# A change to a kernel

A Trainium2 kernel in raw Bass. Each change is traced through the code before it is run; then its result is given, and at the end why.

## The inputs

From the reference program:

~~~python
D_MODEL = 1024
BATCH = 1
SEQ = 512
DEPTH = 2
D_MIX = D_MODEL
CHUNK = 128
A_GROUPS = 4
A_WIDTH = D_MIX // 4
A_HEAD = A_WIDTH // A_GROUPS
B_GROUPS = 4
B_WIDTH = D_MIX // 4
CONV_W = 3
C_HEADS = 4
C_WIDTH = D_MIX // 2
C_HEAD = C_WIDTH // C_HEADS
ROPE_BASE = 10000.0
D_PROJ = 2 * A_WIDTH + 3 * B_WIDTH + 4 * C_WIDTH
D_FF = 2816
MACARON = 0.5
EPS = 1e-6
N_EVEN = (DEPTH + 1) // 2
N_ODD = DEPTH // 2
POOL_DIM = D_MODEL // 2
POOL_WINDOWS = (2, 4, 8, 16)
N_POOL_GROUPS = len(POOL_WINDOWS)
POOL_GROUP_DIM = POOL_DIM // N_POOL_GROUPS
MLA_HEADS = 8
QK_NOPE_DIM = 64
QK_ROPE_DIM = 32
QK_DIM = QK_NOPE_DIM + QK_ROPE_DIM
V_HEAD_DIM = 64
Q_LORA_RANK = 256
KV_LORA_RANK = 128
Q_BLOCK = 128
EVEN_IN_DIM = POOL_DIM + Q_LORA_RANK + KV_LORA_RANK + QK_ROPE_DIM
EVEN_MIX_DIM = POOL_DIM + MLA_HEADS * V_HEAD_DIM
LRU_WIDTH = D_MODEL
LRU_HEADS = 4
LRU_HEAD_DIM = LRU_WIDTH // LRU_HEADS
CONV_WIDTH = 4
LRU_C = 8.0
MEM_TOKENS = 256
MEM_HEADS = 4
RMS_EPS = 1e-6
def setup_inputs(seed=0):
    out = dict(first_inputs(seed))
    for name, value in second_inputs(seed + 1).items():
        if name != "x":
            out[name + "_2"] = value
    return out
def setup_inputs(seed=0):
    import zlib
    import numpy as np
    out = dict(_drawn_inputs(seed))
    spreads = {}
    factors = {'ev_norm_2': 4.138,
     'ev_pool_scale_2': 4.693,
     'ev_q_norm_2': 8.0,
     'ev_kv_norm_2': 8.0,
     'od_norm_2': 4.72,
     'od_b_rgate_2': 8.0,
     'od_b_igate_2': 8.0,
     'xa_norm_x_2': 8.0,
     'xa_norm_mem_2': 8.0,
     'ffn_norm_2': 3.138,
     'final_norm_2': 2.792}
    for name, (base, spread) in spreads.items():
        noise = np.random.default_rng([zlib.crc32(name.encode()), seed]).standard_normal(out[name].shape)
        drawn = base * np.exp(spread * noise) if base else spread * noise
        out[name] = __import__('jax').numpy.asarray(drawn.astype(out[name].dtype))
    for name, factor in factors.items():
        out[name] = (out[name] * factor).astype(out[name].dtype)
    return out
~~~

## The kernel

This version passes the check below. Parts that the changes do not touch are left out, as marked.

~~~python
from contextlib import ExitStack
import numpy as np
import concourse.bass as bass
from concourse import mybir
F32 = mybir.dt.float32
F32R = mybir.dt.float32r
I32 = mybir.dt.int32
ALU = mybir.AluOpType
ACT = mybir.ActivationFunctionType
AX = mybir.AxisListType
P = 128
SEQ = 512
D = 1024
KD = D // P
NB = SEQ // P
# ... lines 16 to 22 left out
MEM = 256
# ... lines 24 to 27 left out
MLA_HEADS = 8
# ... lines 29 to 31 left out
XH = 4
# ... lines 33 to 39 left out
M2_STAGE = 6
# ... lines 41 to 45 left out
    at = 0
# ... lines 47 to 52 left out
    at = 0
# ... lines 54 to 92 left out
U = unit_order()
# ... lines 94 to 102 left out
    "m2_tensor": "fsum kvsum qsum kv_up q_up pool_up",
# ... lines 104 to 122 left out
    def tick(self, name, *event, by=1):
        of = SEMAPHORE.get(name, name)
        self.counts[of] = self.counts.get(of, 0) + by
        self.values[(name, *event)] = self.counts[of]
        return self.handle(of), by
    def at(self, name, *event):
        return self.handle(SEMAPHORE.get(name, name)), self.known[(name, *event)] if self.known else 1
class Memory:
    def __init__(self, nc, ctx):
# ... lines 132 to 140 left out
        self.sq, self.xs, self.sd = sb("sq", SEQ), sb("xs", SEQ), sb("sd", SEQ)
        self.ones, self.ident = sb("ones", P, side="right"), sb("ident", P, side="right")
        self.epsilons, self.later = sb("epsilons", P, side="right"), sb("later", P, side="right")
# ... lines 144 to 146 left out
        self.bank = [ctx.enter_context(nc.psum_tensor(f"bank{n}", [P, 512], F32)) for n in range(8)]
# ... lines 148 to 150 left out
        self.m2 = self.mixer2_tiles()
        self.xa = [self.memory_tiles(a) for a in range(2)]
        self.m3 = self.mixer3_tiles()
    def sb(self, name, cols, dt=F32, side="left"):
# ... lines 155 to 157 left out
        for name, cols, dt in table:
# ... lines 159 to 170 left out
    def mixer1_tiles(self, l):
        return self.scoped(f"m1{l}", [
            ("yh", KD * SEQ, F32R), ("yl", KD * SEQ, F32R), ("ct", SEQ, F32), ("sn", SEQ, F32),
            ("dk", C_HEADS * SEQ, F32), ("ws", 4 * P, F32), ("bs", 2 * P, F32), ("kr", SEQ, F32), ("qr", SEQ, F32),
# ... lines 175 to 178 left out
    def mixer2_tiles(self):
        outer = self.stack
        with ExitStack() as st:
            self.stack = st
            out = self.scoped("m2", [("yh", KD * SEQ, F32R), ("yl", KD * SEQ, F32R)])
            out |= self.group("m2", [
                ("below_ub2", 6 * SEQ, F32), ("ub2", 2 * SEQ, F32), ("below_rot", 6 * SEQ, F32), ("rot", 2 * SEQ, F32),
                ("Q", MLA_HEADS * SEQ, F32), ("K", MLA_HEADS * SEQ, F32),
                ("V", NB * SEQ, F32)])
            out |= self.scoped("m2", [("ch2", SEQ, F32R), ("cl2", SEQ, F32R)])
            out |= self.group("m2", [
                ("pr0", 10 * P, F32), ("pr1", 10 * P, F32), ("pt", 10 * P, F32), ("ub0", SEQ + 16, F32), ("ub1", SEQ + 16, F32),
# ... lines 191 to 196 left out
    def memory_tiles(self, a):
        return self.scoped(f"xa{a}", [
# ... lines 199 to 202 left out
            ("mx0", NB, F32), ("mx1", NB, F32), ("sums0", NB, F32), ("sums1", NB, F32), ("pt", 2 * SEQ, F32),
# ... lines 204 to 216 left out
def seq(t, k, n=SEQ):
    return t[:, k * n:(k + 1) * n]
# ... lines 219 to 227 left out
            return lambda m: M.lc(l, "next", m)
    name, at = {6: ("xax", 0), 7: ("ffn", 0), 8: ("od", 0), 9: ("xax", 8), 10: ("ffn", 8), 11: ("final2", 0)}[i]
    return lambda m: M.rc(name, at + m)
LENS = [SEQ - P * i for i in range(NB)]
OFFS = [sum(LENS[:i]) for i in range(NB)]
# ... lines 233 to 239 stand in the diff
def score_part(bank, i, a=0, b=None):
    at = SCORE_AT[i][1]
    return bank[SCORE_AT[i][0]][:, at + a:at + (WIDE[i] if b is None else b)]
def tensor_program(pe, S, M):
    bank = M.bank
# ... lines 245 to 254 left out
    def part(key, out, pairs, which, first, last, arrive=None):
        u = U[key]
# ... lines 257 to 268 left out
    def unit(key, out, pairs, first=True, last=True, arrive=None):
        u = U[key]
        hi, lo = M.whi[u % SLOTS], M.wlo[u % SLOTS]
        pe.wait_ge(*S.at("hi", u))
        for k, (h, l) in enumerate(pairs):
# ... lines 274 to 278 left out
        for k, (h, l) in enumerate(pairs):
# ... lines 280 to 282 left out
    def high(key, out, arrive=None):
        hi = M.whi[U[key] % SLOTS]
        pe.wait_ge(*S.at("hi", U[key]))
# ... lines 286 to 290 left out
    def low(key, out):
        lo = M.wlo[U[key] % SLOTS]
        pe.wait_ge(*S.at("lo", U[key]))
        for k in range(KD):
            mm = pe.matmul(out, seq(lo, k, P), gx[k][0], start=False, stop=k == KD - 1)
        mm.then_inc(*S.tick("used", U[key]))
    def project(key, out, i=None):
        unit(key, out, gx, arrive=[("gx", i - 1, k) for k in range(KD)] if i is not None else None)
    def product3(out, u, cols, h, l, first, last):
        hi, lo = M.whi[u % SLOTS], M.wlo[u % SLOTS]
        pe.matmul(out, hi[:, cols], h, start=first, stop=False)
        pe.matmul(out, hi[:, cols], l, start=False, stop=False)
        return pe.matmul(out, lo[:, cols], h, start=False, stop=last)
# ... lines 304 to 333 left out
        i, T = F_STAGE[f], M.f[f]
# ... lines 335 to 344 left out
        i, T = M1_STAGE[l], M.m1[l]
# ... lines 346 to 414 left out
    def mixer2():
        T = M.m2
# ... lines 417 to 420 left out
        sums = claim(6, "Rn_root")
# ... lines 422 to 435 left out
        for pair in range(MLA_HEADS // 2):
# ... lines 437 to 449 left out
        for half in range(2):
# ... lines 451 to 539 left out
        for which in ((6, 3), (7,)):
# ... lines 541 to 546 left out
        i, T = XA_STAGE[a], M.xa[a]
# ... lines 548 to 642 left out
        T = M.m3
# ... lines 644 to 679 left out
def scalar_program(act, S, M, T_in):
    bank = M.bank
# ... lines 682 to 689 left out
    def ahead(key):
        split_hi(U[key] + AHEAD)
# ... lines 692 to 695 left out
    def residual(i, keys):
        per, gain = len(keys) // KD, gain_after(M, i)
        if i == M2_STAGE - 1:
            act.wait_ge(*S.at("hidden", 3, KF - 1))
            act.dma_start(M.m2["rsin"][:, :].bitcast(I32), T_in["pos"]).then_inc(*S.tick("pos2", by=16))
        for m in range(KD):
# ... lines 702 to 704 left out
            if i == M2_STAGE - 1 and m == 2:
                for name in ("rsin", "rcos"):
                    act.wait_ge(*S.at("angle", name))
                    act.activation(M.m2[name][:, :], M.m2[name][:, :], ACT.Sin).then_inc(*S.tick("sin", name))
# ... lines 709 to 711 left out
            if i < F_STAGE[5]:
                act.activation(seq(M.gxh, m), seq(M.x, m), ACT.Copy, scale=gain(m)).then_inc(*S.tick("gxh", i, m))
            if i == M2_STAGE - 1:
                act.wait_ge(*S.at("acc2", m - 1))
                act.activation(M.sd[:, :], seq(M.x, m), ACT.Square, scale=M.rc("final1", m)).then_inc(*S.tick("sq2", m))
    def fresh():
        act.wait_ge(*S.at("rcol"))
        for m in range(KD):
            act.wait_ge(*S.at(f"x_tile{m}"))
            act.activation(seq(M.gxh, m), seq(M.x, m), ACT.Copy, scale=M.rc("first", m)).then_inc(
# ... lines 722 to 730 left out
        i, T = F_STAGE[f], M.f[f]
# ... lines 732 to 741 left out
    def mixer1(l):
        i, T = M1_STAGE[l], M.m1[l]
        act.wait_ge(*S.at("gx", i - 1, KD - 1))
        for t, src in ((T["ct"], T_in["cos"]), (T["sn"], T_in["sin"]), (T["dk"], T_in["decay"]),
                       (T["ws"], T_in["ws"][l]), (T["bs"], T_in["bs"][l])):
            act.dma_start(t[:, :], src).then_inc(*S.tick("tables", l, by=16))
# ... lines 748 to 758 left out
        for n in range(2):
            act.wait_ge(*S.at("var", l, n))
            act.activation((T["kr"], T["qr"])[n][:, :], bank[4 + n][:, :], ACT.Sqrt, bias=EPS, scale=1.0 / 64).then_inc(
                *S.tick("vroot", l, n))
        def head_root(h):
# ... lines 764 to 766 left out
            act.activation(T["inv"][:, :], bank[4][:, :], ACT.Sqrt, bias=EPS, scale=1.0 / P).then_inc(
                *S.tick("hroot", l, h))
        for h in range(C_HEADS):
            ahead(("m1", l, 4 + 4 * h))
            if h:
                head_root(h - 1)
            ahead(("m1", l, 5 + 4 * h))
            ahead(("m1", l, 6 + 4 * h))
# ... lines 775 to 777 left out
            act.activation(T["vtok"][:, :], bank[4][:, :], ACT.Copy).then_inc(*S.tick("vtok", l, h))
            ahead(("m1", l, 7 + 4 * h))
# ... lines 780 to 788 left out
        for j in range(2):
            act.wait_ge(*S.at("gturn", l, j))
            act.activation(seq(T["vtg"], j), bank[6 + j][:, :], ACT.Copy).then_inc(*S.tick("vtg", l, j))
        for n in range(20, 26):
            ahead(("m1", l, n))
        residual(i, [("o1", l, m) for m in range(KD)])
    def mixer2():
        T = M.m2
        act.wait_ge(*S.at("gx", M2_STAGE - 1, KD - 1))
        act.dma_start(T["inv"][:, :], T_in["invcnt"]).then_inc(*S.tick("inv2", by=16))
        ahead(("m2", 0))
        act.wait_ge(*S.at("fsum"))
        act.wait_ge(*S.at("acc", M2_STAGE - 1, KD - 1))
        act.activation(M.sq[:, :], bank[6][:, :], ACT.Sqrt, bias=EPS * EPS, scale=1.0 / D).then_inc(*S.tick("Rn_root"))
        root(M2_STAGE)
        ahead(("m2", 2))
        act.wait_ge(*S.at("c", 2))
        act.activation(T["ub0"][:, 0:SEQ], seq(T["Q"], 6), ACT.Square).then_inc(*S.tick("csq2", 2))
        ahead(("m2", 3))
        for j in range(2):
            act.wait_ge(*S.at("c", j))
            act.activation(T[f"ub{1 + j}"][:, 0:SEQ], seq(T["Q"], 4 + j), ACT.Square).then_inc(*S.tick("csq2", j))
        act.wait_ge(*S.at("kvsum"))
        act.activation(seq(T["Q"], 0), bank[7][:, :], ACT.Sqrt, bias=EPS, scale=1.0 / P).then_inc(*S.tick("kvroot"))
        ahead(("m2", 1))
        act.wait_ge(*S.at("cn", 2))
        act.activation(T["ch2"][:, :], seq(T["Q"], 6), ACT.Copy).then_inc(*S.tick("ch", 2))
        act.wait_ge(*S.at("qsum"))
        act.activation(seq(T["Q"], 1), bank[7][:, :], ACT.Sqrt, bias=EPS, scale=0.5 / P).then_inc(*S.tick("qroot"))
        ahead(("m2", 4))
        for j in range(2):
            act.wait_ge(*S.at("cn", j))
            act.activation(T[f"ch{j}"], seq(T["Q"], 4 + j), ACT.Copy).then_inc(*S.tick("ch", j))
        ahead(("kvup",))
        for pair in range(MLA_HEADS // 2):
            act.wait_ge(*S.at("kv_up", pair))
            act.activation(T["K"][0:64, 2 * pair * SEQ:(2 * pair + 1) * SEQ], bank[h_bank(pair)][0:64, :],
                           ACT.Copy).then_inc(*S.tick("knope", pair))
# ... lines 827 to 835 stand in the diff
            act.activation(seq(T["yh"], j), M.sd[:, :], ACT.Copy).then_inc(*S.tick("pooled_hi", j))
        def pool_hi(j):
# ... lines 838 to 854 stand in the diff
                    act.wait_ge(*S.at("q_up", half, 2) if e == 0 else S.at("used", U[("qup", half)]))
# ... lines 856 to 908 stand in the diff
            keep_values(h)
        load_memory(0)
        residual(M2_STAGE, [("o2", m) if m > 1 else None for m in range(KD)])
    def load_memory(a):
        act.dma_start(M.xa[a]["mem"][:, :].rearrange("p (k t) -> p k t", k=KD),
                      T_in["memT"].rearrange("(k p) t -> p k t", p=P)).then_inc(*S.tick("mem", a, by=16))
    def memory(a):
        i, T = XA_STAGE[a], M.xa[a]
        scale = (D // XH) ** -0.5
        def both(kind, h):
            for j in range(2):
                ahead((kind, a, h, j))
        def keep_values(h):
# ... lines 922 to 924 left out
            act.activation(T[f"Vh{h % 2}"][:, :], bank[6][:, :], ACT.Copy).then_inc(*S.tick("Vh", a, h))
        def exponentials(h):
            n = h % 2
            if h > 1:
                act.wait_ge(*S.at("turn3", a, h - 2, 1))
            for s in range(2):
                act.wait_ge(*S.at("mx3", a, h, s))
                for e in range(2):
                    m = 2 * s + e
                    act.activation(seq(T[f"pr{n}"], m, MEM), seq(bank[4 + s], e, MEM), ACT.Exp,
                                   bias=T[f"mx{n}"][:, m:m + 1], scale=scale,
                                   accum_out=T[f"sums{n}"][:, m:m + 1]).then_inc(*S.tick("exp3", a, h, m))
        def turned(h):
            if h:
                act.wait_ge(*S.at("pv3", a, h - 1, 1))
            for s in range(2):
                act.wait_ge(*S.at("turn3", a, h, s))
                act.activation(seq(T["pt"], s), bank[6 + s][:, :], ACT.Copy).then_inc(*S.tick("pt3", a, h, s))
        ahead(("xq", a, 0, 0))
        root(i)
        ahead(("xq", a, 0, 1))
        both("xq", 1)
        act.wait_ge(*S.at("msum", a))
        act.wait_ge(*S.at("rstd", i))
        act.activation(M.sd[:, 0:MEM], bank[7][:, 0:MEM], ACT.Sqrt, bias=EPS, scale=1.0 / D).then_inc(*S.tick("mroot", a))
# ... lines 950 to 953 left out
        exponentials(0)
# ... lines 955 to 957 left out
        exponentials(1)
        turned(0)
        both("xq", 3)
        turned(1)
        both("xk", 2)
        both("xk", 3)
        exponentials(2)
        both("xv", 2)
        exponentials(3)
        keep_values(2)
        turned(2)
        both("xv", 3)
        keep_values(3)
        ahead(("xo", a, 0))
        turned(3)
        residual(i, [("xo", a, m) if m else None for m in range(KD)])
    def mixer3():
        T = M.m3
        root(M3_STAGE)
        act.wait_ge(*S.at("gx", M3_STAGE - 1, KD - 1))
        act.dma_start(T["pos"][:, :], T_in["pos"]).then_inc(*S.tick("pos3", by=16))
        act.wait_ge(*S.at("lam", "ready"))
        act.activation(T["lt"][:, 0:8], T["lt"][:, 0:8], ACT.Exp, scale=-1.0).then_inc(*S.tick("lam_exp"))
        def conv_hi(h, j):
            act.wait_ge(*S.at("cv3", h, j, 2))
            if h > 1:
                act.wait_ge(*S.at("used", U[("m3w", h - 2)]))
            act.activation(seq(T[f"xh{h % 2}"], j), seq(T[f"xc{h % 2}"], j), ACT.Copy).then_inc(*S.tick("xh", h, j))
        def recurrence(h):
            n = h % 2
            act.wait_ge(*S.at("used", U[("m3w", h)]))
# ... lines 989 to 991 left out
            for j in range(2):
                act.activation(seq(T["rr"], j), bank[4 + j][:, :], ACT.Sigmoid,
                               bias=T["hc"][:, 2 * n + j:2 * n + j + 1]).then_inc(*S.tick("sig", h, j))
            for j in range(2):
                act.activation(seq(T["ii"], j), bank[6 + j][:, :], ACT.Sigmoid,
                               bias=T["hc"][:, 4 + 2 * n + j:5 + 2 * n + j]).then_inc(*S.tick("sig", h, 2 + j))
# ... lines 998 to 1002 left out
            for j in range(2):
                act.activation(seq(T["aa"], j), seq(T["rr"], j), ACT.Exp, scale=-1.0).then_inc(*S.tick("decayed", h, j))
# ... lines 1005 to 1015 left out
        for h in (0, 2):
# ... lines 1017 to 1028 left out
            ahead(("m3w", h + 1))
            ahead(("m3g", h + 1, 0))
            ahead(("m3g", h + 1, 1))
# ... lines 1032 to 1035 left out
    for m in range(0, KD, 2):
        act.dma_start(seq(M.x, m), T_in["xT"][m * P:(m + 1) * P, :]).then_inc(*S.tick(f"x_tile{m}", by=16))
    for l in range(DEPTH):
        act.dma_start(M.lcols[l][:, :], T_in["lcols"][l]).then_inc(*S.tick("lcols", by=16))
# ... lines 1040 to 1051 left out
    act.wait_ge(*S.at("rstd", 11))
    act.activation(M.sd[:, 0:NB], bank[7][:, 0:NB], ACT.Sqrt, bias=EPS, scale=1.0 / D).then_inc(*S.tick("root", 12))
    for m in range(0, KD, 2):
        act.wait_ge(*S.at("xo", m))
        act.dma_start(T_in["outT"][m * P:(m + 1) * P, :], seq(M.x, m)).then_inc(*S.tick("out_act", by=16))
# ... lines 1057 to 1065 left out
def bank_plan():
# ... lines 1067 to 1085 left out
    out["c", 2], out["c", 0], out["c", 1], out["rk"] = ring.many(4)
    out["ub", 0], out["ub", 1], out["ub", 2], out["ub", 3] = 4, 7, 3, 7
    for pair in range(MLA_HEADS // 2):
        out["knope", pair] = ring.next()
    for half in range(2):
# ... lines 1091 to 1097 stand in the diff
            ffn(4)
            residual(F_STAGE[4])
            for h in (0, 2):
                for e in range(2):
                    out["xp", h + e, 0], out["xp", h + e, 1] = ring.many(2)
# ... lines 1103 to 1114 left out
def h_bank(h):
    return BANK["knope", h]
def p_bank(j):
    return BANK["pool", j]
def q_bank(half, e):
    return BANK["q", half, e]
def vector_program(dve, S, M):
    bank = M.bank
    def at_bank(*key):
        return bank[BANK[key]]
    def rstd(i):
        dve.wait_ge(*S.at("root", i))
        dve.reciprocal(M.R[:, :], M.sd[:, :]).then_inc(*S.tick("rstd", i))
    def used(*key):
        return S.at("used", U[key])
    def scale_x(m):
        dve.scalar_tensor_tensor(seq(M.x, m), seq(M.x, m), M.rc("final1", m), M.R[:, :], ALU.mult, ALU.mult).then_inc(
            *S.tick("x_scaled", m))
    def rope_angles():
        T = M.m2
# ... lines 1135 to 1144 left out
        dve.tensor_scalar(whole, angle, 1.0 / TWO_PI, 12582912.0, ALU.mult, ALU.add).then_inc(*S.tick("angle", 2))
        dve.wait_ge(*S.at("angle", 2))
        dve.tensor_scalar(whole, whole, -12582912.0, None, ALU.add).then_inc(*S.tick("angle", 3))
        for n, part in enumerate((p1, p2, p3)):
            dve.wait_ge(*S.at("angle", 3 + n))
            dve.scalar_tensor_tensor(angle, whole, -part, angle, ALU.mult, ALU.add).then_inc(*S.tick("angle", 4 + n))
        dve.wait_ge(*S.at("angle", 6))
        dve.tensor_scalar(rsin, angle, 3.141592, -3.141592, ALU.min, ALU.max).then_inc(*S.tick("angle", "rsin"))
        dve.tensor_scalar(angle, angle, float(np.pi / 2), None, ALU.add).then_inc(*S.tick("angle", 7))
# ... lines 1154 to 1156 left out
        dve.tensor_tensor(angle, angle, whole, ALU.add).then_inc(*S.tick("angle", 9))
        dve.wait_ge(*S.at("angle", 9))
        dve.tensor_scalar(angle, angle, 3.141592, -3.141592, ALU.min, ALU.max).then_inc(*S.tick("angle", "rcos"))
    def residual(i, last, scale):
        gain = gain_after(M, i)
        dve.wait_ge(*(S.at("y2", KD - 1) if i == M2_STAGE else S.at("sum", i)))
        dve.memset(M.acc[:, :], 0.0).then_inc(*S.tick("acc", i, -1))
        if i == M2_STAGE - 1:
# ... lines 1165 to 1172 stand in the diff
                dve.wait_ge(*S.at("sin", "rsin"))
                dve.tensor_scalar(M.m2["rsin"][:, :], M.m2["rsin"][:, :], M.rc("sign"), None, ALU.mult).then_inc(
                    *S.tick("rope_table"))
            dve.wait_ge(*used(*last(m)))
            dve.wait_ge(*S.at("acc", i, m - 1))
            if i == M2_STAGE - 1:
                dve.wait_ge(*S.at("acc2", m - 1))
            if i == M2_STAGE:
                dve.wait_ge(*S.at("x_scaled", m))
            elif i:
# ... lines 1183 to 1185 left out
            dve.scalar_tensor_tensor(seq(M.x, m), at_bank("xs", i, m)[:, :], scale, seq(M.x, m), ALU.mult,
                                     ALU.add).then_inc(*S.tick("xs", i, m))
            if i == F_STAGE[5]:
                if m < KD - 1:
                    dve.wait_ge(*S.at("sq", i, m))
                    dve.tensor_tensor(M.acc[:, :], M.acc[:, :], M.sq[:, :], ALU.add).then_inc(*S.tick("acc", i, m))
# ... lines 1192 to 1196 left out
            dve.tensor_tensor(M.acc[:, :], M.acc[:, :], M.sq[:, :], ALU.add).then_inc(*S.tick("acc", i, m))
            if i == M2_STAGE - 1:
                dve.wait_ge(*S.at("acc2", m - 1))
                dve.wait_ge(*S.at("sq2", m))
                dve.tensor_tensor(M.R[:, :], M.R[:, :], M.sd[:, :], ALU.add).then_inc(*S.tick("acc2", m))
    def fresh():
# ... lines 1203 to 1207 left out
        for m in range(1, KD):
# ... lines 1209 to 1211 left out
            dve.tensor_tensor(M.acc[:, :], M.acc[:, :], M.squares[m][:, :],
                              ALU.add).then_inc(*S.tick("acc", -1, m))
    def ffn(f):
        i, T = F_STAGE[f], M.f[f]
        for m in range(KF):
            if m == 0:
                rstd(i)
                dve.wait_ge(*S.at("rstd", i))
# ... lines 1220 to 1236 left out
    def mixer1(l):
        i, T = M1_STAGE[l], M.m1[l]
        def split(src, tile):
            dve.tensor_scalar(seq(T["yh"], tile), src, 1.0, None, ALU.mult).then_inc(*S.tick("y1h", l, tile))
            dve.wait_ge(*S.at("y1h", l, tile))
            dve.tensor_tensor(seq(T["yl"], tile), src, seq(T["yh"], tile).bitcast(F32), ALU.subtract).then_inc(
# ... lines 1243 to 1246 left out
        dve.scalar_tensor_tensor(T["centring"][:, :], M.ones[:, :], -1.0 / P, M.ident[:, :], ALU.mult, ALU.add).then_inc(
            *S.tick("centring", l))
        dve.memset(T["z"][:, 0:2], 0.0).then_inc(*S.tick("z0", l))
        for j in range(4):
            if j == 0:
                rstd(i)
                dve.wait_ge(*S.at("rstd", i))
# ... lines 1254 to 1265 left out
            if j == 2:
                for n in range(2):
                    dve.wait_ge(*S.at("mean", l, n))
                    dve.scalar_tensor_tensor(seq(T["vg"], n), bank[4 + n][:, :], -1.0 / 64, seq(T["vg"], n), ALU.mult,
                                             ALU.add).then_inc(*S.tick("centred", l, n))
# ... lines 1271 to 1288 left out
        def rotate(h, e, out):
# ... lines 1290 to 1300 left out
            dve.tensor_tensor(out[:, :], out[:, :], T["t1"][:, :], ALU.add).then_inc(*S.tick("rope", l, h, e))
        dve.wait_ge(*S.at("rot_table", l))
        for h in range(C_HEADS):
# ... lines 1304 to 1319 left out
            for n, (b, o) in enumerate(((5, 0), (6, 0), (7, 0), (7, 256))):
# ... lines 1321 to 1329 left out
        for j in range(2):
            dve.wait_ge(*S.at("gmix", l, j))
            bias = seq(T["bs"], j, P)[:, None, :].to_broadcast([P, NB, P])
# ... lines 1333 to 1335 left out
            dve.tensor_tensor(T["ga"][:, :].rearrange("p (n t) -> p n t", n=NB),
                              bank[4 + j][:, :].rearrange("p (n t) -> p n t", n=NB), bias, ALU.add).then_inc(
# ... lines 1338 to 1344 left out
        for j in range(2):
# ... lines 1346 to 1357 left out
            for n in (1, 2):
                dve.wait_ge(*S.at("cv", l, j, n - 1))
                dve.scalar_tensor_tensor(cg[:, :], z[:, n:n + SEQ], M.lc(l, "conv", 2 * n + j), cg[:, :], ALU.mult,
                                         ALU.add).then_inc(*S.tick("cv", l, j, n))
# ... lines 1362 to 1369 left out
    def mixer2():
        T = M.m2
        tmp, Rn, pooled = M.xs, M.sq, M.sd
        dve.wait_ge(*S.at("Rn_root"))
        dve.reciprocal(Rn[:, :], Rn[:, :]).then_inc(*S.tick("Rn"))
        dve.wait_ge(*used("m2", 0))
# ... lines 1376 to 1381 stand in the diff
            dve.wait_ge(*S.at("csq2", j))
        dve.tensor_tensor(T["ub1"][:, 0:SEQ], T["ub1"][:, 0:SEQ], T["ub2"][:, 0:SEQ], ALU.add).then_inc(*S.tick("cadd"))
        rest = seq(T["Q"], 0)
        dve.wait_ge(*S.at("kvroot"))
        dve.reciprocal(rest, rest).then_inc(*S.tick("kv_rstd"))
        dve.wait_ge(*S.at("kv_rstd"))
        dve.scalar_tensor_tensor(seq(T["Q"], 6), seq(T["Q"], 6), M.rc("kvn"), rest, ALU.mult, ALU.mult).then_inc(
            *S.tick("cn", 2))
        def latent_lo(j):
            dve.wait_ge(*S.at("ch", j))
            out, hi = (T["cl2"][:, :], T["ch2"][:, :]) if j == 2 else (T[f"cl{j}"], T[f"ch{j}"])
            dve.tensor_tensor(out, seq(T["Q"], 4 + j), hi.bitcast(F32), ALU.subtract).then_inc(*S.tick("latent", j))
        rk = seq(T["Q"], 7)
        dve.wait_ge(*used("m2", 1))
        dve.tensor_tensor(rk, bank[BANK["rk"]][:, :], Rn[:, :], ALU.mult).then_inc(*S.tick("rk"))
        latent_lo(2)
        rest = seq(T["Q"], 1)
        dve.wait_ge(*S.at("qroot"))
        dve.reciprocal(rest, rest).then_inc(*S.tick("q_rstd"))
        dve.wait_ge(*S.at("q_rstd"))
        for j in range(2):
            dve.scalar_tensor_tensor(seq(T["Q"], 4 + j), seq(T["Q"], 4 + j), M.rc("qn", j), rest, ALU.mult,
# ... lines 1404 to 1410 stand in the diff
        dve.tensor_tensor(tmp[64:96, :], rk[96:P, :], T["rsin"][96:P, :], ALU.mult).then_inc(*S.tick("rk_s"))
# ... lines 1412 to 1421 stand in the diff
        def pool_in(j):
            dve.wait_ge(*used("m2", 4 + j))
            dve.wait_ge(*(S.at("pool_in", j - 1) if j else S.at("pads")))
# ... lines 1425 to 1438 stand in the diff
            if j == 0:
                dve.wait_ge(*S.at("inv2"))
            dve.tensor_tensor(T["first"][:, :], src[:, 16:32], seq(T["inv"], j, 16), ALU.mult).then_inc(
                *S.tick("win", j, "head"))
            dve.wait_ge(*S.at("win", j, "head"))
            dve.tensor_tensor(pooled[:, 0:16], T["first"][:, :], T["ub0"][:, 16:32], ALU.subtract).then_inc(
                *S.tick("pool_in", j))
        def pooled_lo(j):
            dve.wait_ge(*S.at("pooled_hi", j))
            dve.tensor_tensor(seq(T["yl"], j), pooled[:, :], seq(T["yh"], j).bitcast(F32), ALU.subtract).then_inc(
                *S.tick("pooled", j))
        def pool_lo(j):
            dve.wait_ge(*S.at("pool_hi", j))
            dve.scalar_tensor_tensor(seq(T["yl"], j), bank[p_bank(j)][:, :], M.rc("pool", j),
                                     seq(T["yh"], j).bitcast(F32), ALU.mult, ALU.subtract).then_inc(
# ... lines 1454 to 1461 stand in the diff
            dve.tensor_tensor(tmp[:, :], bank[q_bank(half, 1)][:, :], T["rsin"][:, :], ALU.mult).then_inc(
# ... lines 1463 to 1471 stand in the diff
        def maxima(h):
            n = h % 2
            mx = T[f"mx{n}"]
            def top(i, masked):
# ... lines 1476 to 1482 stand in the diff
            pair = bank[1][:, 2 * P:].rearrange("p (a t) -> p a t", a=2)
            dve.tensor_tensor(pair, pair, M.later[:, None, :].to_broadcast([P, 2, P]), ALU.add).then_inc(
                *S.tick("mask2", h, 0))
            dve.wait_ge(*S.at("mx2_raw", h, 3))
# ... lines 1487 to 1493 stand in the diff
            dve.wait_ge(*S.at("mx2_raw", h, 1))
            dve.tensor_scalar(mx[:, 0:3], mx[:, 0:3], -scale, None, ALU.mult).then_inc(*S.tick("mx2", h, 0))
        def normalise(h):
            n = h % 2
            dve.wait_ge(*S.at("exp2", h, 1))
            dve.reciprocal(T[f"sums{n}"][:, :], T[f"sums{n}"][:, :]).then_inc(*S.tick("recip2", h))
            dve.wait_ge(*S.at("recip2", h))
            for i in SCORE_ORDER:
                rows = T[f"pr{h % 2}"][:, ROW_AT[i]:ROW_AT[i] + WIDE[i]]
                dve.tensor_scalar(rows, rows, T[f"sums{n}"][:, i:i + 1], None, ALU.mult).then_inc(*S.tick("pn2", h, i))
        def keep_pair(pair):
            tile = 4 + pair
            dve.wait_ge(*S.at("yf", 2 * pair + 1))
# ... lines 1507 to 1510 left out
        maxima(0)
        normalise(0)
        maxima(1)
        normalise(1)
# ... lines 1515 to 1520 stand in the diff
        maxima(3)
        normalise(3)
# ... lines 1523 to 1528 stand in the diff
        maxima(5)
        normalise(5)
        pool_in(3)
        pool_lo(0)
        maxima(6)
        windows(3)
# ... lines 1535 to 1545 stand in the diff
    def memory(a):
        i, T = XA_STAGE[a], M.xa[a]
        scale = (D // XH) ** -0.5
        rstd(i)
        dve.wait_ge(*S.at("mem", a))
        half = KD * MEM // 2
        for n in range(2):
            part = T["mem"][:, n * half:(n + 1) * half]
            dve.tensor_tensor(T[f"pr{n}"][:, :], part, part, ALU.mult).then_inc(*S.tick("msq", a, n))
        sq = T["pr0"]
        dve.wait_ge(*S.at("msq", a, 1))
        dve.tensor_tensor(sq[:, :], sq[:, :], T["pr1"][:, :], ALU.add).then_inc(*S.tick("msq", a, 2))
        dve.wait_ge(*S.at("msq", a, 2))
        dve.tensor_tensor(sq[:, 0:512], sq[:, 0:512], sq[:, 512:1024], ALU.add).then_inc(*S.tick("msq", a, 3))
        dve.wait_ge(*S.at("msq", a, 3))
        dve.wait_ge(*S.at("sum", i))
        dve.tensor_tensor(M.acc[:, 0:MEM], sq[:, 0:MEM], sq[:, MEM:2 * MEM], ALU.add).then_inc(*S.tick("macc", a))
# ... lines 1563 to 1570 left out
        def queries(h):
            for j in range(2):
# ... lines 1573 to 1575 left out
                dve.wait_ge(*S.at("rstd", i))
# ... lines 1577 to 1592 left out
        def maxima(h):
            n = h % 2
            for s in range(2):
                c = slice(2 * s, 2 * s + 2)
                dve.wait_ge(*S.at("score3", a, h, s))
                dve.tensor_reduce(T[f"mx{n}"][:, c], bank[4 + s][:, :].rearrange("p (a t) -> p a t", a=2), AX.X,
                                  ALU.max).then_inc(*S.tick("mx3_raw", a, h, s))
                dve.wait_ge(*S.at("mx3_raw", a, h, s))
                dve.tensor_scalar(T[f"mx{n}"][:, c], T[f"mx{n}"][:, c], -scale, None, ALU.mult).then_inc(
                    *S.tick("mx3", a, h, s))
        def normalise(h):
            n = h % 2
            dve.wait_ge(*S.at("exp3", a, h, NB - 1))
            dve.reciprocal(T[f"sums{n}"][:, :], T[f"sums{n}"][:, :]).then_inc(*S.tick("recip3", a, h))
            dve.wait_ge(*S.at("recip3", a, h))
            for m in range(NB):
                rows = seq(T[f"pr{n}"], m, MEM)
                dve.tensor_scalar(rows, rows, T[f"sums{n}"][:, m:m + 1], None, ALU.mult).then_inc(
# ... lines 1611 to 1652 left out
    def mixer3():
        T = M.m3
# ... lines 1655 to 1662 left out
        dve.tensor_scalar(w, e, 2.0, None, ALU.add).then_inc(*S.tick("lam", 2))
# ... lines 1664 to 1671 left out
        for n in (15, 13, 11, 9, 7, 5, 3):
            dve.wait_ge(*S.at("series", n + 2, 1))
            dve.tensor_scalar(hc[:, :], hc[:, :], 1.0 / n, None, ALU.add).then_inc(*S.tick("series", n, 0))
# ... lines 1675 to 1690 left out
        def x_tile(h, j):
# ... lines 1692 to 1702 left out
            for k in range(3):
                if k:
                    dve.wait_ge(*S.at("cv3", h, j, k - 1))
                dve.scalar_tensor_tensor(c, xp[:, 2 + k:2 + k + SEQ], col("cw", 8 * (k + 1)), c, ALU.mult,
                                         ALU.add).then_inc(*S.tick("cv3", h, j, k))
# ... lines 1708 to 1712 left out
        def recurrence(h):
            n = h % 2
            for j in range(2):
# ... lines 1716 to 1718 left out
                dve.scalar_tensor_tensor(seq(T["rr"], j), seq(T["rr"], j), sp8[:, h * 2 + j:h * 2 + j + 1], cut[:, :],
                                         ALU.mult, ALU.add).then_inc(*S.tick("la", h, j))
# ... lines 1721 to 1742 left out
            for j in range(2):
                dve.wait_ge(*S.at("drive", h, j))
                dve.wait_ge(*S.at("decayed", h, j))
                dve.tensor_tensor_scan(seq(T["t"], j), seq(T["aa"], j), seq(T["uu"], j), 0.0, ALU.mult,
                                       ALU.add).then_inc(*S.tick("scan", h, j))
# ... lines 1748 to 1800 left out
    dve.reciprocal(M.sd[:, NB:2 * NB], M.sd[:, 0:NB]).then_inc(*S.tick("rstd", 12))
    dve.wait_ge(*S.at("rstd", 12))
# ... lines 1803 to 1810 left out
def pool_program(pool, S, M):
# ... lines 1812 to 1818 left out
    pool.memset(M.later[:, :], 0.0).then_inc(*S.tick("fill", "later"))
    pool.wait_ge(*S.at("fill", "later"))
    pool.affine_select(out=M.later[:, :], in_=M.later[:, :], compare_op=ALU.is_ge, fill=NEG, base=0,
                       pattern=[[-1, P]], channel_multiplier=1).then_inc(*S.tick("masks", "later"))
# ... lines 1823 to 1826 left out
        pool.wait_ge(*S.at("hi", u))
        pool.tensor_tensor(M.wlo[r][:, :], M.raw[r][:, :], M.whi[r][:, :].bitcast(F32), ALU.subtract).then_inc(
            *S.tick("lo", u))
def sync_program(sp, S, M, T_in):
# ... lines 1831 to 1841 stand in the diff
    sp.wait_ge(*S.at("out_sp"))
def build(nc, T_in, known):
    with ExitStack() as ctx:
        S, M = Signals(nc, ctx, known), Memory(nc, ctx)
# ... lines 1846 to 1858 left out
def stream(i):
# ... lines 1860 to 1881 left out
    q = i["ev_w_q_up_2"][0].reshape(2, P, MLA_HEADS, QK)
# ... lines 1883 to 1888 left out
    kv = i["ev_w_kv_up_2"][0].reshape(P, MLA_HEADS, 2, 64).transpose(0, 2, 1, 3).reshape(1, P, UNIT)
# ... lines 1890 to 1910 left out
def tables():
    half = P // 2
# ... lines 1913 to 1960 left out
~~~

## The check

Each version is built for the chip and then run in the instruction-level simulator with its race detector on. The run must end, and the outputs must be finite and agree with the reference within bounds. A version can fail by a data race, a semaphore race, a deadlock, NaN or inf, wrong values, a read of memory that it has not written, or a refusal by the build. The simulator fills memory that was never written with NaN and refuses most reads of bytes that still belong to an earlier tile. The race detector takes semaphore waits and drains, with what follows from them, as order. Queue order serves between TensorE's matmuls and transposes, except in the row-tile case below; on another engine it does not order a compute instruction's write after an earlier compute instruction's read, whatever the distance. It also counts as data races, when nothing orders them, two engines on one PSUM bank and 32-partition quadrant, reads included; two matmuls from different row tiles of one tiling mode into one bank and quadrant; and two Pool instructions in which different Q7 cores both read or both write the same 16 partitions, the cores being counted from each operand's start partition. A wait on an engine's compute instruction covers its earlier compute instructions. Most reads of SBUF or PSUM bytes last written under another tensor's name are refused, padding included.

## Change 1, to the kernel above

~~~diff
--- before.py
+++ after.py
@@ -233,7 +233,7 @@
 ROW_AT = [P * i * (i + 1) // 2 for i in range(NB + 1)]
 WIDE = [(i + 1) * P for i in range(NB)]
 COL_AT = (0, 4 * P, 8 * P, 7 * P)
-SCORE_AT = ((1, 3 * P), (0, 0), (1, 0), (2, 0))
+SCORE_AT = ((1, 3 * P), (2, 0), (1, 0), (0, 0))
 TURN_AT = ((4, 0), (5, 0), (4, 0), (5, 3 * P))
 SCORE_ORDER = (3, 2, 0, 1)
 TURN_COPIES = ((0, 0, 4 * P), (4 * P, 1, 4 * P), (8 * P, 2, 2 * P))
@@ -827,9 +827,6 @@
         for n in range(NB):
             act.wait_ge(*S.at("kv_up", NB + n) if n < NB - 1 else S.at("used", U[("kvup",)]))
             act.activation(seq(T["V"], n), bank[5 + n % 2][:, :], ACT.Copy).then_inc(*S.tick("V", n))
-        act.wait_ge(*S.at("rk_turned"))
-        for h in range(MLA_HEADS):
-            act.dma_start(T["K"][64:96, h * SEQ:(h + 1) * SEQ], seq(T["Q"], 7)[64:96, :]).then_inc(*S.tick("kr2", by=16))
         ahead(("qup", 0))
         def pooled_hi(j):
             act.wait_ge(*S.at("pool_in", j))
@@ -838,17 +835,12 @@
             act.wait_ge(*(S.at("pool_up", j) if j < 3 else S.at("used", U[("poolw",)])))
             act.activation(seq(T["yh"], j), bank[p_bank(j)][:, :], ACT.Copy, scale=M.rc("pool", j)).then_inc(
                 *S.tick("pool_hi", j))
-        pooled_hi(0)
         for j in range(3):
             act.wait_ge(*S.at("latent", j))
         for half in range(2):
-            act.wait_ge(*S.at("rot_q", half))
             if half:
                 ahead(("qup", 1))
-                act.wait_ge(*S.at("kr2"))
-            for e in range(4):
-                act.dma_start(T["Q"][64:96, (half * 4 + e) * SEQ:(half * 4 + e + 1) * SEQ],
-                              T["rot"][32 * e:32 * e + 32, 0:SEQ]).then_inc(*S.tick(f"qr{half}", e, by=16))
+                pooled_hi(0)
             for e in range(4):
                 h, b, rows = half * 4 + e, bank[q_bank(half, 2 + e // 2)], slice(e % 2 * 64, e % 2 * 64 + 64)
                 if e % 2 == 0:
@@ -856,53 +848,55 @@
                 act.activation(T["Q"][0:64, h * SEQ:(h + 1) * SEQ], b[rows, :], ACT.Copy).then_inc(
                     *S.tick("qnope", half, e))
         scale = QK ** -0.5
-        def exponentials(h):
+        def exponential(h, i):
             n = h % 2
-            if h > 1:
-                act.wait_ge(*S.at("turn2", h - 2, 2))
-            for i in SCORE_ORDER:
-                act.wait_ge(*S.at("mx2", h, i // 3))
-                act.activation(T[f"pr{h % 2}"][:, ROW_AT[i]:ROW_AT[i] + WIDE[i]], score_part(bank, i), ACT.Exp,
-                               bias=T[f"mx{n}"][:, i:i + 1], scale=scale, accum_out=T[f"sums{n}"][:, i:i + 1]).then_inc(
-                    *S.tick("exp2", h, i))
-        def turned(h):
-            if h:
-                act.wait_ge(*S.at("pv2", h - 1))
-            for to, j, cols in TURN_COPIES:
-                act.wait_ge(*S.at("turn2", h, j))
-                b, at = TURN_AT[j]
-                act.activation(T["pt"][:, to:to + cols], bank[b][:, at:at + cols], ACT.Copy).then_inc(
-                    *S.tick("pt2", h, j))
+            act.wait_ge(*S.at("mx2", h, i // 3))
+            act.activation(T[f"pr{n}"][:, ROW_AT[i]:ROW_AT[i] + WIDE[i]], score_part(bank, i), ACT.Exp,
+                           bias=T[f"mx{n}"][:, i:i + 1], scale=scale, accum_out=T[f"sums{n}"][:, i:i + 1]).then_inc(
+                *S.tick("exp2", h, i))
+        def turned(h, n):
+            to, j, cols = TURN_COPIES[n]
+            act.wait_ge(*S.at("turn2", h, j))
+            b, at = TURN_AT[j]
+            act.activation(T["pt"][:, to:to + cols], bank[b][:, at:at + cols], ACT.Copy).then_inc(*S.tick("pt2", h, j))
         def keep_values(h):
             n = h % 2
             act.wait_ge(*S.at("pv2", h))
             if h > 1:
                 act.wait_ge(*S.at("y2", 4 + (h - 2) // 2))
             act.activation(M.acc[n * 64:n * 64 + 64, :], bank[6][0:64, :], ACT.Copy).then_inc(*S.tick("yf", h))
-        exponentials(0)
+        for i in SCORE_ORDER:
+            exponential(0, i)
         ahead(("m2", 5))
         for h in range(MLA_HEADS):
-            turned(h)
+            if h:
+                act.wait_ge(*S.at("pv2", h - 1))
+                act.wait_ge(*S.at("turn2", h - 1, 2))
+            turned(h, 0)
+            turned(h, 1)
+            if h + 1 < MLA_HEADS:
+                exponential(h + 1, 3)
+                exponential(h + 1, 2)
+            turned(h, 2)
+            if h + 1 < MLA_HEADS:
+                exponential(h + 1, 0)
+                exponential(h + 1, 1)
             if h == 1:
                 ahead(("m2", 6))
+                pooled_hi(1)
             elif h == 2:
                 ahead(("m2", 7))
-            elif h == 4:
-                ahead(("poolw",))
-            elif h == 6:
-                pooled_hi(3)
-                ahead(("o2", 0))
-            if h + 1 < MLA_HEADS:
-                exponentials(h + 1)
-            if h == 1:
-                pooled_hi(1)
             elif h == 3:
                 pooled_hi(2)
             elif h == 4:
+                ahead(("poolw",))
                 pool_hi(0)
             elif h == 5:
                 pool_hi(1)
                 pool_hi(2)
+                ahead(("o2", 0))
+            elif h == 6:
+                pooled_hi(3)
             elif h == 7:
                 pool_hi(3)
                 ahead(("o2", 1))
@@ -1091,7 +1085,7 @@
         for e in range(4):
             out["q", half, e] = ring.next()
     out["pool", 0], out["pool", 1], out["pool", 2], out["pool", 3] = 3, 7, 3, 3
-    for m, b in enumerate((7, 2, 1, 0, 3, 7, 2, 1)):
+    for m, b in enumerate((7, 0, 1, 2, 3, 7, 0, 1)):
         out["xs", M2_STAGE, m] = b
     for a in range(2):
         if a:
@@ -1165,8 +1159,6 @@
             dve.wait_ge(*S.at("hidden", 3, KF - 1))
             dve.memset(M.R[:, :], 0.0).then_inc(*S.tick("acc2", -1))
         for m in range(KD):
-            if i == M2_STAGE and m:
-                scale_x(m)
             if i == M2_STAGE - 1 and m == 1:
                 rope_angles()
             if i == M2_STAGE - 1 and m == 4:
@@ -1376,6 +1368,8 @@
         dve.wait_ge(*S.at("Rn"))
         dve.tensor_tensor(seq(T["Q"], 6), at_bank("c", 2)[:, :], Rn[:, :], ALU.mult).then_inc(*S.tick("c", 2))
         for j in range(2):
+            if j:
+                rstd(M2_STAGE)
             dve.wait_ge(*used("m2", 2 + j))
             dve.tensor_tensor(seq(T["Q"], 4 + j), at_bank("c", j)[:, :], Rn[:, :], ALU.mult).then_inc(*S.tick("c", j))
         for j in range(2):
@@ -1404,7 +1398,10 @@
                                      ALU.mult).then_inc(*S.tick("cn", j))
         latent_lo(0)
         latent_lo(1)
-        rstd(M2_STAGE)
+        for pair in range(MLA_HEADS // 2):
+            dve.wait_ge(*S.at("kv_up", pair))
+            dve.tensor_scalar(T["K"][0:64, (2 * pair + 1) * SEQ:(2 * pair + 2) * SEQ], bank[h_bank(pair)][64:P, :], 1.0,
+                              None, ALU.mult).then_inc(*S.tick("knope_odd", pair))
         dve.wait_ge(*S.at("rk"))
         dve.wait_ge(*S.at("sin", "rcos"))
         dve.wait_ge(*S.at("rope_table"))
@@ -1412,10 +1409,6 @@
         dve.tensor_tensor(rk[64:96, :], rk[64:96, :], T["rcos"][64:96, :], ALU.mult).then_inc(*S.tick("rk_c"))
         dve.wait_ge(*S.at("rk_c"))
         dve.tensor_tensor(rk[64:96, :], rk[64:96, :], tmp[64:96, :], ALU.add).then_inc(*S.tick("rk_turned"))
-        for pair in range(MLA_HEADS // 2):
-            dve.wait_ge(*S.at("kv_up", pair))
-            dve.tensor_scalar(T["K"][0:64, (2 * pair + 1) * SEQ:(2 * pair + 2) * SEQ], bank[h_bank(pair)][64:P, :], 1.0,
-                              None, ALU.mult).then_inc(*S.tick("knope_odd", pair))
         dve.wait_ge(*S.at("qsum"))
         for j in range(3):
             dve.memset(T[f"ub{j}"][:, 0:16], 0.0).then_inc(*S.tick("pads"))
@@ -1425,14 +1418,14 @@
             dve.tensor_tensor(T["ub0"][:, 16:], at_bank("ub", j)[:, :], Rn[:, :], ALU.mult).then_inc(*S.tick("ub", j))
         def windows(j):
             dve.wait_ge(*S.at("ub", j))
-            src, n = T["ub0"], 1
             for lev in range(j + 1):
-                dst = T[f"ub{1 + lev % 2}"]
+                n, src, dst = 1 << lev, T[f"ub{(lev + 1) % 2 + 1 if lev else 0}"], T[f"ub{1 + lev % 2}"]
                 lo = 2 * n - 1
                 dve.tensor_tensor(dst[:, lo:SEQ + 16], src[:, lo:SEQ + 16], src[:, lo - n:SEQ + 16 - n], ALU.add).then_inc(
                     *S.tick("win", j, lev))
                 dve.wait_ge(*S.at("win", j, lev))
-                src, n = dst, 2 * n
+        def means(j):
+            n, src = 2 << j, T[f"ub{1 + j % 2}"]
             dve.wait_ge(*(S.at("pooled", j - 1) if j else S.at("rstd", M2_STAGE)))
             dve.scalar_tensor_tensor(pooled[:, :], src[:, 16:SEQ + 16], 1.0 / n, T["ub0"][:, 16:], ALU.mult,
                                      ALU.subtract).then_inc(*S.tick("win", j, "mean"))
@@ -1454,8 +1447,7 @@
                 *S.tick("pool_lo", j))
         def turn_queries(half):
             dve.wait_ge(*S.at("q_up", half, 0))
-            if half:
-                dve.wait_ge(*S.at("qr0", 3))
+            dve.wait_ge(*(S.at("qr0", 3) if half else S.at("rk_turned")))
             dve.tensor_tensor(T["rot"][:, 0:SEQ], bank[q_bank(half, 0)][:, :], T["rcos"][:, :], ALU.mult).then_inc(
                 *S.tick("rot_a", half))
             dve.wait_ge(*S.at("q_up", half, 1))
@@ -1463,9 +1455,10 @@
                 *S.tick("rot_b", half))
             dve.wait_ge(*S.at("rot_b", half))
             dve.tensor_tensor(T["rot"][:, 0:SEQ], T["rot"][:, 0:SEQ], tmp[:, :], ALU.add).then_inc(*S.tick("rot_q", half))
+        turn_queries(0)
         pool_in(0)
         windows(0)
-        turn_queries(0)
+        means(0)
         pooled_lo(0)
         turn_queries(1)
         scale = QK ** -0.5
@@ -1476,7 +1469,7 @@
                 dve.wait_ge(*S.at("mask2", h, masked))
                 dve.reduce_max(mx[:, i:i + 1], score_part(bank, i), AX.X).then_inc(*S.tick("mx2_raw", h, i))
             dve.wait_ge(*S.at("score2", h, 3))
-            dve.tensor_tensor(bank[2][:, 3 * P:], bank[2][:, 3 * P:], M.later[:, :], ALU.add).then_inc(
+            dve.tensor_tensor(bank[0][:, 3 * P:], bank[0][:, 3 * P:], M.later[:, :], ALU.add).then_inc(
                 *S.tick("mask2", h, 3))
             top(3, 3)
             dve.wait_ge(*S.at("score2", h, 0))
@@ -1487,7 +1480,7 @@
             dve.tensor_scalar(mx[:, 3:4], mx[:, 3:4], -scale, None, ALU.mult).then_inc(*S.tick("mx2", h, 1))
             top(2, 0)
             dve.wait_ge(*S.at("score2", h, 1))
-            dve.tensor_tensor(bank[0][:, P:2 * P], bank[0][:, P:2 * P], M.later[:, :], ALU.add).then_inc(
+            dve.tensor_tensor(bank[2][:, P:2 * P], bank[2][:, P:2 * P], M.later[:, :], ALU.add).then_inc(
                 *S.tick("mask2", h, 1))
             top(0, 0)
             top(1, 1)
@@ -1515,6 +1508,7 @@
         pool_in(1)
         maxima(2)
         windows(1)
+        means(1)
         normalise(2)
         keep_pair(0)
         pooled_lo(1)
@@ -1523,6 +1517,7 @@
         pool_in(2)
         maxima(4)
         windows(2)
+        means(2)
         normalise(4)
         keep_pair(1)
         pooled_lo(2)
@@ -1535,11 +1530,15 @@
         normalise(6)
         pool_lo(1)
         pool_lo(2)
+        means(3)
         maxima(7)
         keep_pair(2)
         pooled_lo(3)
+        scale_x(0)
+        scale_x(1)
         normalise(7)
-        scale_x(0)
+        for m in range(2, KD):
+            scale_x(m)
         pool_lo(3)
         keep_pair(3)
         residual(M2_STAGE, lambda m: ("o2", m), 1.0)
@@ -1831,11 +1830,25 @@
     sp.dma_start(M.rcol[:, :], T_in["rcols"]).then_inc(*S.tick("rcol", by=16))
     for m in range(1, KD, 2):
         sp.dma_start(seq(M.x, m), T_in["xT"][m * P:(m + 1) * P, :]).then_inc(*S.tick(f"x_tile{m}", by=16))
+    def turned_queries(half):
+        sp.wait_ge(*S.at("rot_q", half))
+        for e in range(4):
+            sp.dma_start(M.m2["Q"][64:96, (half * 4 + e) * SEQ:(half * 4 + e + 1) * SEQ],
+                         M.m2["rot"][32 * e:32 * e + 32, 0:SEQ]).then_inc(*S.tick(f"qr{half}", e, by=16))
     for u in range(NU):
         r = u % SLOTS
         if u >= SLOTS:
             sp.wait_ge(*S.at("lo", u - SLOTS))
         sp.dma_start(M.raw[r][:, :], T_in["stream"][u]).then_inc(*S.tick(f"loaded{r}", u, by=16))
+        if u == U[("m2", 7)]:
+            sp.wait_ge(*S.at("rk_turned"))
+            sp.dma_start(M.m2["K"][64:96, :].rearrange("p (h t) -> p h t", h=MLA_HEADS),
+                         seq(M.m2["Q"], 7)[64:96, :][:, None, :].to_broadcast([32, MLA_HEADS, SEQ])).then_inc(
+                *S.tick("kr2", by=16))
+            turned_queries(0)
+        if u == U[("poolw",)]:
+            sp.wait_ge(*S.at("kr2"))
+            turned_queries(1)
     for m in range(1, KD, 2):
         sp.wait_ge(*S.at("xo", m))
         sp.dma_start(T_in["outT"][m * P:(m + 1) * P, :], seq(M.x, m)).then_inc(*S.tick("out_sp", by=16))
~~~

### Trace

1. Hunks in order.
- `SCORE_AT`: score 1 goes to bank 2, score 3 to bank 0.
- Scalar: the `kr2` and `qr` DMAs go, with their waits on `rk_turned`, `rot_q` and `kr2`; `pooled_hi(0)` moves into half 1.
- Scalar: `exponential(h, i)` and `turned(h, n)` are interleaved; `ahead` calls move, and `pooled_hi(3)` follows the exponentials of head 7.
- Bank plan: `xs` of M2_STAGE becomes 7,0,1,2,3,7,0,1.
- Vector: `scale_x` leaves `residual`; `rstd(M2_STAGE)` and `knope_odd` come earlier; `windows` is split into `windows` and `means`; `turn_queries(0)` precedes `pool_in(0)`; mask literals 0 and 2 swap.
- Sync: one broadcast DMA for `kr2`, eight for `qr0`/`qr1`, inside the stream loop.

2. Score banks. `score_part(bank, 3)` is bank 0, columns 0..511, and its last block 384..511 is masked by `bank[0][:, 3 * P:]`. Score 1 is bank 2, columns 0..255, masked at `bank[2][:, P:2 * P]`. Bank 1 keeps score 2 at 0..383 and score 0 at 384..511; `bank[1][:, 2 * P:]` covers both diagonals. The three agree. How the tensor program claims a bank for a score is left out.

3. Removed ACT waits: does `qnope` overwrite something still read? It writes `Q[0:64]`, tiles 0..7. Tiles 0 and 1 were `rest`, read by the `cn` operations; tiles 4..6 are the latents, read by ACT and by `latent_lo`. ACT still waits on `latent` 0, 1 and 2, all after the `cn` operations. Tile 7 was written over all rows by `rk`, issued before `latent_lo(2)`, so that wait covers it. The rotary turn and the kr2 DMA use rows 64 and up only. `act.wait_ge(*S.at("latent", j))` closes it.

4. Rotary DMAs on sync. The kr2 source is `seq(Q, 7)[64:96]` as [32, 8 with step 0, 512]; the destination is `K[64:96, :]` viewed [32, 8, 512]. Partitions stay in dim 0 on both sides. The Trainium skill says a DMA source may repeat, while a destination must name each element once; this one does. fp32 to fp32 needs no cast. One DMA gives kr2 = 16 instead of 128, and `S.at` reads the recorded total, so waits follow it.
`turned_queries(0)` writes rows 64:96 of tiles 0..3, whose DVE reads precede `rot_q`. `turned_queries(1)` writes tiles 4..7. Tile 7 is the kr2 source: `sp.wait_ge(*S.at("kr2"))` orders it. ACT reads of tiles 4..6 are ordered through `ch`, then `latent_lo`, then `rot_q` 1. For `rot`, half 1 waits `qr0`,3 = 64, the full count of four DMAs.

5. Can sync block a weight load that its own waits need? It loads `("m2", 7)`, then waits `rk_turned` and `rot_q` 0. The `ahead` calls suggest the order m2 0,2,3,1,4, kvup, qup 0, qup 1, m2 5,6,7, poolw, o2. Both waits need units up to qup 0. After loading poolw it waits `rot_q` 1, which needs `pooled_lo(0)`, hence `pooled_hi(0)`, which ACT reaches after `ahead(("qup", 1))`. That splits unit qup 1 + AHEAD; poolw is four further on, so AHEAD up to 4 is safe. `unit_order` and AHEAD are left out. A slot holds raw, hi and lo of about 4 KiB each beside the large m2 tiles, so a large AHEAD is unlikely.

6. DVE before the heads. `rstd(M2_STAGE)` at j = 1 waits `root`, which ACT issues before any `csq2`, so nothing in ACT's queue ahead of it needs `c` 1. It overwrites `M.R` after the sum that root reads; `Rn` is `M.sq`, and `means(0)` still waits on `rstd` before writing `M.sd`. `knope_odd` needs only `kv_up`, which rests on the latent 2 already produced; ACT reads rows 0:64 and DVE rows 64:128 of that bank, which are different quadrants.

7. `turn_queries(0)` before `pool_in(0)`. `tmp` was read by `rk_turned`; the new wait `S.at("rk_turned")` orders the `rot_b` write. Would q_up(0,0) or (0,1) need bank 4, which `ub` 0 holds until `pool_in(0)`? The ring's members are left out; banks 4 to 7 are named by hand for `ub`, V and sums here, which fits a ring of 0..3. No printed line puts a query in bank 4.

8. `windows`. lev 0: n=1, ub0 to ub1. lev 1: n=2, ub1 to ub2. lev 2: n=4, ub2 to ub1. lev 3: n=8, ub1 to ub2. `means(j)` has n = 2,4,8,16 and sources ub1, ub2, ub1, ub2, the last destinations. Between `windows(3)` and `means(3)` come `normalise(6)`, `pool_lo(1)` and `pool_lo(2)`, none writing `ub0` or `ub2`. `pool_in(j)` still waits for `pool_in` j-1 before `ub0` is replaced.

9. ACT head loop. At h=0: turned 0 and 1, exponentials (1,3), (1,2), turned 2, then (1,0), (1,1). At h=3, exponentials of head 4 write `pr0`, last read by the turns of head 2; the wait is `turn2`, 2, 2. `pt` is rewritten after `pv2` 2. At h=7 no exponential is issued. `sums` follows the same wait, since turns follow `pn2`.
Exponential (h+1, 2) waits `mx2` h+1, 0, so all four scores of h+1 must be issued before pv2 of h, which needs `pt2` h, 2. DVE finishes `normalise(h)` before `maxima(h+1)`, so the turns of h do not depend on these exponentials. Turn 2 reuses bank 4 and needs only the copy of turn 0, already issued. Scores placed before or after the turns both work; only scores after pv2 would close a cycle. That tensor order is left out.

10. `ahead(("o2", 0))` now stands at h=5, before `pooled_hi(3)`. Does it wait for `used` of poolw, which needs `pooled_hi(3)`? In the passing code `ahead(("o2", 1))` at h=7 precedes `keep_values(7)`, and o2 0 cannot finish without head 7. So `ahead` of a unit does not wait for the unit directly before it. `ahead(("o2", 0))` therefore needs at most `used` of m2 7. `pool_hi(1)` comes first: its bank 7 was taken from `ub` 3, read by `pool_in(3)` after that very `used`. No cycle.

11. Tail. DVE runs `means(3)`, `maxima(7)`, `keep_pair(2)`, `pooled_lo(3)`. ACT's exponentials of head 7 need `maxima(7)`, which precedes `pooled_lo(3)`; `pooled_hi(3)` then needs `means(3)`, also earlier. `keep_pair(2)` needs `yf` 5, issued at the end of h=5. No cycle.

12. `scale_x` 0..7 runs once each, before `residual`, which still waits `x_scaled` m. `M.R` holds the M2 rstd since step 6, and nothing printed rewrites it before then. The xs list follows the swapped score banks: bank 0 is freed first, by exponential (7,3).

13. No printed line leads to a failure. The riskiest new access is the sync write into `Q` tile 7 while kr2 reads it; `sp.wait_ge(*S.at("kr2"))` closes it. The remaining risk is a cycle through the unseen tensor order or ring. The forecast is a pass.

Verdict before the run: it passes the check (chance of passing: 80 in 100).

### Result

The version passed the check. It also gave the right result on a Trainium2 chip.

## Why change 1 passed

A near version failed with a data race:

~~~text
RaceCondition: Single-core race (core 0)
WRITE(xs) without proper synchronization with prior op READ(xs) which is DVE instruction #920, but this WRITE is only synchronized with DVE instructions through #919.
Prior Instruction I-24793 : DVE TensorTensor wait:S[m2_vector]>=42 out=[dt.float32@m2_Q_set+265728:[[4096, 32], [1, 512]]] in=[dt.float32@m2_Q_set+265728:[[4096, 32], [1, 512]], dt.float32@xs_set+32768:[[512, 32], [1, 512]]] op=AluOpType.add  update:S[m2_vector]++1
[cut]
~~~

From that version to this one:

~~~diff
--- before.py
+++ after.py
@@ -1448,6 +1448,5 @@
         def turn_queries(half):
             dve.wait_ge(*S.at("q_up", half, 0))
-            if half:
-                dve.wait_ge(*S.at("qr0", 3))
+            dve.wait_ge(*(S.at("qr0", 3) if half else S.at("rk_turned")))
             dve.tensor_tensor(T["rot"][:, 0:SEQ], bank[q_bank(half, 0)][:, :], T["rcos"][:, :], ALU.mult).then_inc(
                 *S.tick("rot_a", half))
~~~

The easiest place to break was the scratch tile `tmp`, which is `M.xs`. `rk_s` fills `tmp[64:96, :]`, the add that ticks `rk_turned` reads it, and `rot_b` in `turn_queries(0)` overwrites the whole tile. All three run on DVE. The task's checker rule decides: outside TensorE, queue order does not put a compute instruction's write after an earlier compute instruction's read.

Before the change, `pool_in(0)` and `windows(0)` stood between them. Their waits on `pads` and `win`, both ticked by later DVE instructions, covered the read. The change calls `turn_queries(0)` straight after the pads, so that cover is gone. The new `dve.wait_ge(*(S.at("qr0", 3) if half else S.at("rk_turned")))` replaces it.

The near version waited only `if half:`. Its message names the prior read as DVE #920: an add on 32 partitions of `m2_Q` and `xs`, which is the `rk_turned` add. The write was ordered only through #919, likely the `rk_c` multiply that the add waits for. The message does not name the writer; likely it is `rot_b`.

The trace in hindsight. The forecast was right. Step 7 decided it: `tmp` was read by `rk_turned` and the new wait orders the `rot_b` write. Step 13 ranked the `Q` tile 7 write as riskiest instead.

Step 3 is false in "all after the `cn` operations": `latent_lo(2)` is issued after `cn` 2 but before `cn` 0 and 1. The waits on `latent` 0 and 1 carry that cover.

Steps 2, 5, 7 and 9 left the score claims, `AHEAD` and unit order, ring members and tensor order open, and steps 5 and 10 inferred from them. The pass shows that no cycle or bank race came of these in this version.

To carry over. When a block on one engine is moved earlier, check each scratch tile it overwrites for a prior read on that same engine, and ask which wait in the skipped code had ordered that read before the write.
